# A change to a kernel

A Trainium2 kernel in Tile for eight cores. Each change is traced through the code before it is run; then its result is given, and at the end why.

## The inputs

From the reference program:

~~~python
D_MODEL = 1024
BATCH = 1
SEQ = 512
DEPTH = 2
HEAD_DIM = 64
SC_WIDTH = 512
SC_TAPS = 3
DA_HEADS = 8
DA_WIDTH = DA_HEADS * HEAD_DIM
DA_PAIRS = ((128, 1), (512, 4), (2048, 16))
CC_WIDTH = 512
CC_TAPS = 31
SB_HEADS = 8
SB_WIDTH = SB_HEADS * HEAD_DIM
BLOCK_Q = 128
D_FF = 2816
FFN_TAPS = 3
REL_BUCKETS = 32
REL_MAX_DIST = 2048
EPS = 1e-6
N_EVEN = (DEPTH + 1) // 2
N_ODD = DEPTH // 2
EVEN_IN = 3 * SC_WIDTH + 3 * DA_WIDTH
EVEN_MIX = SC_WIDTH + DA_WIDTH
ODD_IN = 2 * CC_WIDTH + 3 * SB_WIDTH
ODD_MIX = CC_WIDTH + SB_WIDTH
kernel_name = "hybrid_shortconv_dilated_conformer_stickbreak"
_drawn_inputs = setup_float32
def setup_float32(seed: int = 0) -> dict:
    key = jax.random.key(0)
    ks = jax.random.split(key, 20)
    nrm = lambda k, shape, scale: jax.random.normal(k, shape, jnp.float32) * scale
    return {
        "x": nrm(ks[0], (BATCH, SEQ, D_MODEL), 1.0),
        "norm_g": 1.0 + nrm(ks[1], (DEPTH, 4, D_MODEL), 0.05),
        "rel_bias": nrm(ks[2], (REL_BUCKETS, DA_HEADS), 0.5),
        "w_in_even": nrm(ks[3], (N_EVEN, D_MODEL, EVEN_IN), D_MODEL ** -0.5),
        "w_out_even": nrm(ks[4], (N_EVEN, EVEN_MIX, D_MODEL), EVEN_MIX ** -0.5),
        "w_sc": nrm(ks[5], (N_EVEN, SC_TAPS, SC_WIDTH), SC_TAPS ** -0.5),
        "w_in_odd": nrm(ks[6], (N_ODD, D_MODEL, ODD_IN), D_MODEL ** -0.5),
        "w_out_odd": nrm(ks[7], (N_ODD, ODD_MIX, D_MODEL), ODD_MIX ** -0.5),
        "w_cc": nrm(ks[8], (N_ODD, CC_TAPS, CC_WIDTH), CC_TAPS ** -0.5),
        "b_cc": nrm(ks[9], (N_ODD, CC_WIDTH), 0.02),
        "ln_cc_g": 1.0 + nrm(ks[10], (N_ODD, CC_WIDTH), 0.05),
        "ln_cc_b": nrm(ks[11], (N_ODD, CC_WIDTH), 0.02),
        "w_up": nrm(ks[12], (DEPTH, D_MODEL, 2 * D_FF), D_MODEL ** -0.5),
        "w_ffn_conv": nrm(ks[13], (DEPTH, FFN_TAPS, D_FF), FFN_TAPS ** -0.5),
        "b_ffn_conv": nrm(ks[14], (DEPTH, D_FF), 0.02),
        "w_down": nrm(ks[15], (DEPTH, D_FF, D_MODEL), D_FF ** -0.5),
    }
def setup_float32(seed=0):
    import zlib
    import numpy as np
    out = dict(_drawn_inputs(seed))
    spreads = {}
    factors = {'b_cc': 3.66, 'ln_cc_b': 7.483, 'b_ffn_conv': 3.616}
    for name, (base, spread) in spreads.items():
        noise = np.random.default_rng([zlib.crc32(name.encode()), seed]).standard_normal(out[name].shape)
        drawn = base * np.exp(spread * noise) if base else spread * noise
        out[name] = __import__('jax').numpy.asarray(drawn.astype(out[name].dtype))
    for name, factor in factors.items():
        out[name] = (out[name] * factor).astype(out[name].dtype)
    return out
def setup_inputs():
    return {k: jnp.asarray(v).astype(jnp.bfloat16) for k, v in setup_float32(0).items()}
~~~

## The kernel

This version passes the check below.

~~~python
import math
import ml_dtypes
import numpy as np
import concourse.bass as bass
import concourse.tile as tile
from concourse import masks, mybir
BF = mybir.dt.bfloat16
F32 = mybir.dt.float32
ACT = mybir.ActivationFunctionType
ALU = mybir.AluOpType
AX = mybir.AxisListType
GROUPS = [list(range(8))]
P = 128
S = 512
RW = 64
EPS = 1e-6
NEG = -1e30
WT = (128, 128, 96)
def input_shard_spec():
    ax = ("core_a", "core_b", "hbm")
    return {
        "rel_bias": (None, ax),
        "w_sc": (None, None, ax),
        "w_cc": (None, None, ax),
        "b_cc": (None, ax),
        "w_ffn_conv": (None, None, ax),
        "b_ffn_conv": (None, ax),
    }
def _bias_table():
    d = 511 - np.arange(640)
    dd = np.maximum(d, 1).astype(np.float32)
    large = 16 + (np.log(dd / np.float32(16)) / np.float32(math.log(128)) * np.float32(16)).astype(np.int32)
    large = np.minimum(large, 31)
    b = np.where(d < 16, d, large)
    cnt = (d <= 128).astype(int) + (d % 4 == 0) + (d % 16 == 0)
    ok = (d >= 0) & (cnt > 0)
    t = np.zeros((34, 640), np.float32)
    for x in range(640):
        if ok[x]:
            t[b[x], x] = 1.0
            hi = np.float32(ml_dtypes.bfloat16(math.log(cnt[x])))
            t[32, x] = hi
            t[33, x] = math.log(cnt[x]) - hi
        else:
            t[32, x] = NEG
    return t.astype(ml_dtypes.bfloat16)
def kernel(tc: tile.TileContext, ins: dict, outs: list) -> None:
    nc = tc.nc
    V, A, G, T, SY = nc.vector, nc.scalar, nc.gpsimd, nc.tensor, nc.sync
    x_in = ins["x"][0]
    out = outs[0][0]
    pid = SY.partition_id()
    def gate(dma, after):
        tc.add_manual_dep(
            dma.ins,
            after.ins.name,
            mybir.DependencyInfo(mybir.DependencyClass.Sync, mybir.DependencyReason.DATA),
            reason="gate",
        )
    with tc.manual_schedule(), tc.sbuf_pool(name="cst", bufs=1) as cst, tc.sbuf_pool(name="wk", bufs=1) as wk, tc.sbuf_pool(
        name="wbig", bufs=4
    ) as wbig, tc.psum_pool(name="acc", bufs=6) as acc, tc.psum_pool(name="aux", bufs=2) as aux:
        def ps(pool, shape=(P, S), dt=F32):
            return pool.tile(list(shape), dt, tag="b", name="psb")
        early_cm = tc.sbuf_pool(name="early", bufs=1)
        early = early_cm.__enter__()
        xt = []
        for i in range(4):
            t = early.tile([P, 1024], BF, name=f"x{i}")
            SY.dma_start(out=t[:], in_=x_in[i * P : (i + 1) * P, :])
            xt.append(t)
        rb34 = early.tile([34, 1], BF, name="rb34")
        V.memset(rb34[:], 1.0)
        zer = cst.tile([P, S], BF, name="zer")
        V.memset(zer[:], 0.0)
        epst = cst.tile([P, 1], F32, name="epst")
        V.memset(epst[:], EPS)
        scr = cst.tile([P, 1], F32, name="scr")
        gsc = cst.tile([1, 1], BF, name="gsc")
        avg = cst.tile([RW, RW], BF, name="avg")
        V.memset(avg[:], 1.0 / 512)
        rowsB = early.tile([P, P], BF, name="rowsB")
        V.memset(rowsB[:], 0.0)
        G.dma_start(out=rb34[0:32, :], in_=ins["rel_bias"][:, :])
        oh = early.tile([34, 640], BF, name="oh")
        tab = nc.inline_tensor(_bias_table(), name="biastab")
        G.dma_start(out=oh[:], in_=tab[:])
        rowsA = early.tile([8, P], BF, name="rowsA")
        G.dma_start(out=rowsA[:], in_=ins["norm_g"][0, 0].rearrange("(n p) -> n p", p=P))
        def preload(f):
            A.activation(scr[:], epst[:], f)
        preload(ACT.Sqrt)
        wie = early.tile([P, 8, 3, 2, RW], BF, name="wie")
        wsrc = ins["w_in_even"][0].rearrange("(k p) (h m r c) -> p k h m r c", p=P, h=2, m=3, r=8)
        for m in (1, 0, 2):
            for h in (1, 0):
                SY.dma_start(out=wie[:, :, m, h, :], in_=wsrc[:, :, h, m, bass.ds(pid, 1), :].rearrange("p k r c -> p k (r c)"))
        ident = cst.tile([P, P], BF, name="ident")
        masks.make_identity(nc, ident[:])
        flip = cst.tile([P, P], BF, name="flip")
        G.memset(flip[:], 0.0)
        G.affine_select(out=flip[:], in_=flip[:], compare_op=ALU.not_equal, fill=1.0, base=-127, pattern=[[1, P]], channel_multiplier=1)
        wf = ins["w_ffn_conv"]
        bf_ = ins["b_ffn_conv"]
        wcc = ins["w_cc"][0]
        rowl = [
            (rowsB[24:27, 0:64], ins["w_sc"][0]),
            (rowsB[0:6, :], wf[:, :, 0:128].rearrange("l t c -> (l t) c")),
            (rowsB[6:12, :], wf[:, :, 128:256].rearrange("l t c -> (l t) c")),
            (rowsB[12:18, 0:96], wf[:, :, 256:352].rearrange("l t c -> (l t) c")),
            (rowsB[27:42, :].rearrange("i (b c) -> i b c", b=2), wcc[0:30, :].rearrange("(i b) c -> i b c", b=2)),
            (rowsB[42:43, 0:64], wcc[30:31, :]),
        ]
        for t in range(3):
            rowl.append((rowsB[18 + 2 * t : 20 + 2 * t, 0 : WT[t]], bf_[:, t * 128 : t * 128 + WT[t]]))
        for h in range(2):
            rowl.append((rowsB[43:44, h * 64 : h * 64 + 64], ins["b_cc"][:, :]))
        rowl.append((rowsB[44:52, 0:64], ins["ln_cc_g"][0].rearrange("(r c) -> r c", c=64)))
        rowl.append((rowsB[52:60, 0:64], ins["ln_cc_b"][0].rearrange("(r c) -> r c", c=64)))
        for o_, i_ in rowl[:6]:
            G.dma_start(out=o_, in_=i_)
        def warm(tl, n):
            for _ in range(n):
                T.matmul(tl[:, 0:S], lhsT=zer[:, 0:P], rhs=zer[:], start=True, stop=True, skip_group_check=True)
        wz = ps(aux)
        warm(wz, 9)
        gc0 = early.tile([P, 8], BF, name="gc0")
        bp = ps(aux, (P, 5))
        bh = early.tile([P, 10], BF, name="bh")
        bvh = early.tile([10, P], BF, name="bvh")
        bdr = nc.dram_tensor("bias_rows", [2, 640], BF, kind="Internal")
        def bias_mm():
            for c in range(5):
                T.matmul(bp[:, c : c + 1], lhsT=oh[:, c * P : c * P + P], rhs=rb34[:], start=True, stop=True)
        def bias_row():
            V.tensor_copy(bh[:, 0:5], bp[:])
            V.tensor_sub(bh[:, 5:10], bp[:], bh[:, 0:5])
            pt = ps(aux, (P, 2, P), BF)
            T.transpose(pt[0:10, 0], bh[:], ident[:])
            T.transpose(pt[:, 1, 0:8], rowsA[:], ident[0:8, 0:8])
            V.tensor_copy(bvh[:], pt[0:10, 0])
            V.tensor_copy(gc0[:], pt[:, 1, 0:8])
            SY.dma_start(out=bdr.rearrange("h (c p) -> (h c) p", p=P), in_=bvh[:])
        hT = early.tile([P, 8, S], BF, name="hT")
        ss = early.tile([P, 4], F32, name="xss")
        sd = early.tile([P, 4], F32, name="xsd")
        rs = early.tile([P, 4], F32, name="xrs")
        xns, pts = {}, {}
        def square(i):
            if i == 1:
                sq = early.tile([P, 1024], BF, name="xn", bufs=2)
                V.scalar_tensor_tensor(out=sq[:], in0=xt[i][:], scalar=1.0, in1=xt[i][:], op0=ALU.mult, op1=ALU.mult, accum_out=ss[:, i : i + 1])
            else:
                sq = early.tile([P, 1024], BF, name="xsq")
                A.activation(sq[:], xt[i][:], ACT.Square, accum_out=ss[:, i : i + 1])
        def root(i):
            A.activation(sd[:, i : i + 1], ss[:, i : i + 1], ACT.Sqrt, bias=epst[:], scale=1.0 / 1024)
        def xnorm(i):
            V.reciprocal(rs[:, i : i + 1], sd[:, i : i + 1])
            xns[i] = early.tile([P, 1024], BF, name="xn", bufs=2)
            V.tensor_scalar(out=xns[i][:], in0=xt[i][:], scalar1=rs[:, i : i + 1], scalar2=None, op0=ALU.mult)
        def xtrans(i):
            pts[i] = ps(acc, (P, 8, P), BF)
            for k in range(8):
                T.transpose(pts[i][:, k], xns[i][:, k * P : (k + 1) * P], ident[:])
        def fold(m, eng, k0=0, k1=8):
            w = wie[:, k0:k1, m].rearrange("p k h c -> p k (h c)")
            eng.tensor_tensor(w, w, gc0[:, k0:k1].unsqueeze(2).to_broadcast([P, k1 - k0, P]), op=ALU.mult)
        square(0)
        root(0)
        square(1)
        bias_mm()
        square(2)
        root(1)
        root(2)
        square(3)
        root(3)
        xnorm(0)
        xtrans(0)
        warm(wz, 2)
        xnorm(1)
        bias_row()
        xtrans(1)
        warm(wz, 2)
        xnorm(2)
        xtrans(2)
        warm(wz, 2)
        V.tensor_copy(hT[:, :, 0:P], pts[0][:])
        xnorm(3)
        xtrans(3)
        warm(wz, 1)
        V.tensor_copy(hT[:, :, P : 2 * P], pts[1][:])
        A.activation(hT[:, :, 2 * P : 3 * P], pts[2][:], ACT.Copy)
        fold(1, V, 0, 4)
        fold(1, G, 4, 8)
        V.tensor_copy(hT[:, 0:4, 3 * P :], pts[3][:, 0:4])
        A.activation(hT[:, 4:8, 3 * P :], pts[3][:, 4:8], ACT.Copy)
        preload(ACT.Exp)
        fold(0, V)
        for o_, i_ in rowl[6:]:
            G.dma_start(out=o_, in_=i_)
        fold(2, G)
        xo_b = early.tile([P, S], BF, name="xo_b")
        for h in range(2):
            SY.dma_start(out=xo_b[h * 64 : h * 64 + 64, :], in_=x_in[bass.ds(pid * RW, RW), h * 512 : h * 512 + 512])
        MK = cst.tile([P, S], BF, name="MK")
        G.memset(MK[:], 0.0)
        G.affine_select(out=MK[:], in_=MK[:], compare_op=ALU.is_gt, fill=1.0, base=384, pattern=[[-1, S]], channel_multiplier=1)
        xT = cst.tile([P, S], F32, name="xT")
        G.tensor_copy(xT[:], xo_b[:])
        def load_wout(w):
            t = wbig.tile([P, 8, 1024], BF, tag="big", name="wout")
            src = w.rearrange("(h r p) n -> h p r n", h=2, p=64)
            return t, [
                (lambda h=h, q=q: SY.dma_start(out=t[h * 64 : h * 64 + 64, q * 4 : q * 4 + 4], in_=src[h, :, q * 4 : q * 4 + 4]))
                for q in range(2)
                for h in range(2)
            ]
        def load_up(l):
            t = cst.tile([P, 8, 704], BF, name=f"wup{l}")
            src = ins["w_up"][l].rearrange("(k p) n -> p k n", p=P)
            return t, [
                (
                    lambda h=h, q=q: SY.dma_start(
                        out=t[:, q * 4 : q * 4 + 4, h * 352 : h * 352 + 352],
                        in_=src[:, q * 4 : q * 4 + 4, bass.ds(pid * 352 + h * 2816, 352)],
                    )
                )
                for q in range(2)
                for h in range(2)
            ]
        def load_down(l):
            src = ins["w_down"][l].rearrange("(r c) n -> c r n", c=352)
            ts, fs = [], []
            for t in range(3):
                w = wbig.tile([P, 8, 1024], BF, tag="big", name="wdn")
                for q in range(4):
                    fs.append(
                        lambda w=w, t=t, q=q: SY.dma_start(
                            out=w[0 : WT[t], q * 2 : q * 2 + 2], in_=src[t * 128 : t * 128 + WT[t], q * 2 : q * 2 + 2]
                        )
                    )
                ts.append(w)
            return ts, fs
        def issue(fs, after=None):
            for i, f in enumerate(fs):
                d = f()
                if after is not None:
                    gate(d, after)
        def tick(ap):
            return G.tensor_copy(gsc[:], ap)
        wout0, fs = load_wout(ins["w_out_even"][0])
        issue(fs[0:1])
        Wt = cst.tile([P, 2, S], BF, name="Wt")
        for h in range(2):
            SY.dma_start(out=Wt[:, h], in_=bass.AP(tensor=bdr, offset=h * 640, ap=[[1, P], [1, S]]))
        issue(fs[1:])
        gbc = cst.tile([P, 7, S], BF, name="gbc")
        for h in range(2):
            SY.dma_start(
                out=gbc[h * 64 : h * 64 + 64],
                in_=bass.AP(tensor=ins["norm_g"], offset=1024 + h * 512, ap=[[0, 64], [1024, 7], [1, S]]),
            )
        wup = [None, None]
        wup[0], fs = load_up(0)
        issue(fs)
        recv = {}
        def rtile(name, shape):
            recv[name] = cst.tile(shape, BF, name="r_" + name)
        rtile("ev", [P, 8, RW])
        for l in range(2):
            for t in range(3):
                rtile(f"f{l}{t}", [P, 8, RW])
        for b in range(3):
            for q in range(2):
                rtile(f"h{b}{q}", [P, 8, 4, RW])
        rtile("cc", [RW, 8, RW])
        ydr = cst.tile([P, 8, RW], BF, name="r_yd")
        recv["yd"] = ydr
        def rap(n):
            return recv[n][64:128] if n == "yd" else (recv[n][0:96] if n[0] == "f" and n[-1] == "2" else recv[n][:])
        with tc.collective(replica_groups=GROUPS, shared_outs=[rap(n) for n in recv], sems=len(recv)) as cc:
            semof = {n: cc.sems[i] for i, n in enumerate(recv)}
            def a2a(n, src):
                inc = cc.remote_dma_broadcast_einops(rap(n), src, remote_sem=semof[n], rearrange="R p S f -> S p R f")
                cc.wait_inc(semof[n], inc, acquire=[rap(n)])
            def gather(n, src, pat):
                inc = cc.remote_dma_broadcast_einops(rap(n), src, remote_sem=semof[n], repeat=pat)
                cc.wait_inc(semof[n], inc, acquire=[rap(n)])
            def bcn(ap, n=8):
                return ap.unsqueeze(1).to_broadcast([ap.shape[0], n, RW])
            QO = (3, 2, 1, 0)
            pT = [ps(acc) for _ in range(3)]
            sps = {}
            def inproj(m):
                for k in range(8):
                    T.matmul(pT[m][:], lhsT=wie[:, k, m].rearrange("p h c -> p (h c)"), rhs=hT[:, k, :], start=k == 0, stop=k == 7, skip_group_check=True)
            qT = wk.tile([P, S], BF, name="qT")
            kT = wk.tile([P, S], BF, name="kT")
            vT = wk.tile([P, S], BF, name="vT")
            def biasmm(a):
                N = (a + 1) * P
                sps[a] = ps(acc)
                for h in range(2):
                    T.matmul(sps[a][:, :N], lhsT=flip[:], rhs=Wt[:, h, P * (3 - a) :], start=h == 0, stop=False, skip_group_check=True)
            def qk(a, start):
                N = (a + 1) * P
                T.matmul(sps[a][:, :N], lhsT=qT[64:128, a * P : (a + 1) * P], rhs=kT[64:128, :N], start=start, stop=True, skip_group_check=True)
            inproj(1)
            inproj(0)
            V.tensor_copy(kT[64:128], pT[1][64:128])
            gc = wk.tile([RW, S], F32, name="gc", tag="f", bufs=4)
            A.activation(gc[:], pT[1][0:64], ACT.Copy)
            A.activation(qT[64:128], pT[0][64:128], ACT.Copy, scale=0.125)
            gb = wk.tile([RW, S], F32, name="gb", tag="f", bufs=4)
            A.activation(gb[:], pT[0][0:64], ACT.Copy)
            for a in (3, 2, 1):
                biasmm(a)
            colB = cst.tile([P, 64], F32, name="colB")
            pt = ps(aux, (P, P), BF)
            T.transpose(pt[:], rowsB[:], ident[:])
            V.tensor_copy(colB[:], pt[:, 0:64])
            dsc = cst.tile([RW, 3, RW], BF, name="dsc")
            for t in range(3):
                V.tensor_scalar(out=dsc[:, t], in0=ident[0:64, 0:64], scalar1=colB[0:64, 24 + t : 25 + t], scalar2=None, op0=ALU.mult)
            for a in (3, 2, 1):
                qk(a, False)
            biasmm(0)
            qk(0, False)
            inproj(2)
            early_cm.__exit__(None, None, None)
            ysE = wk.tile([P, 8, RW], BF, name="ysE")
            den = wk.tile([P, 4], F32, name="den")
            nmx = wk.tile([P, 4], F32, name="nmx")
            rdn = wk.tile([P, 4], F32, name="rdn")
            prs = {}
            up = wk.tile([RW, 2 + S], BF, name="up")
            for a in QO:
                N = (a + 1) * P
                V.reduce_max(nmx[:, a : a + 1], sps[a][:, :N], axis=AX.X, negate=True)
                prs[a] = wk.tile([P, S], BF, name="pr", bufs=4)
                A.activation(prs[a][:, :N], sps[a][:, :N], ACT.Exp, bias=nmx[:, a : a + 1], accum_out=den[:, a : a + 1])
            A.activation(vT[64:128], pT[2][64:128], ACT.Copy)
            V.memset(up[:, 0:2], 0.0)
            vr = wk.tile([P, 4, RW], BF, name="vr")
            pv = ps(aux, (P, 4, RW), BF)
            oT = ps(aux)
            def pnorm(a):
                N = (a + 1) * P
                V.reciprocal(rdn[:, a : a + 1], den[:, a : a + 1])
                V.tensor_scalar(out=prs[a][:, :N], in0=prs[a][:, :N], scalar1=rdn[:, a : a + 1], scalar2=None, op0=ALU.mult)
            pps, pts = {}, {}
            def ptrans(a, pr):
                pps[a] = ps(acc, (P, 4, P), BF)
                for b in range(a + 1):
                    T.transpose(pps[a][:, b], pr[:, b * P : (b + 1) * P], ident[:])
            def pevac(a, eng):
                pts[a] = wk.tile([P, 4, P], BF, name="pTs", bufs=4)
                if eng is A:
                    A.activation(pts[a][:, : a + 1], pps[a][:, : a + 1], ACT.Copy)
                else:
                    V.tensor_copy(pts[a][:, : a + 1], pps[a][:, : a + 1])
            def pv_mm(a, oT, vr):
                for b in range(a + 1):
                    T.matmul(oT[64:128, a * P : a * P + P], lhsT=vr[:, b], rhs=pts[a][:, b], start=b == 0, stop=b == a, skip_group_check=True)
            pnorm(3)
            pnorm(2)
            pnorm(1)
            pnorm(0)
            V.tensor_tensor(up[:, 2:], pT[2][0:64], gc[:], op=ALU.mult)
            ptrans(3, prs[3])
            ptrans(2, prs[2])
            for b in range(4):
                T.transpose(pv[:, b], vT[64:128, b * P : (b + 1) * P], ident[64:128, 64:128])
            pevac(3, A)
            V.tensor_copy(vr[:], pv[:])
            ptrans(1, prs[1])
            ptrans(0, prs[0])
            pevac(2, V)
            pevac(1, A)
            pevac(0, V)
            cps = ps(acc)
            for t in range(3):
                T.matmul(cps[0:64, :], lhsT=dsc[:, t], rhs=up[:, t : t + S], start=t == 0, stop=t == 2)
            V.tensor_tensor(ysE[0:64].rearrange("p s f -> p (s f)"), cps[0:64, :], gb[:], op=ALU.mult)
            for a in QO:
                pv_mm(a, oT, vr)
            A.activation(ysE[64:128].rearrange("p s f -> p (s f)"), oT[64:128, :], ACT.Copy)
            a2a("ev", ysE[:])
            preload(ACT.Sqrt)
            pair = cst.tile([P, P], F32, name="pair")
            for a in range(2):
                for b in range(2):
                    G.tensor_copy(pair[a * 64 : a * 64 + 64, b * 64 : b * 64 + 64], ident[a * 64 : a * 64 + 64, a * 64 : a * 64 + 64])
            ge = tick(recv["ev"][0:1, 7, 0:1])
            dff = cst.tile([P, 6, P], BF, name="dff")
            G.tensor_tensor(dff[:], ident[:].unsqueeze(1).to_broadcast([P, 6, P]), colB[:, 12:18].unsqueeze(2).to_broadcast([P, 6, P]), op=ALU.mult)
            late_cm = tc.sbuf_pool(name="late", bufs=1, reuse_waits="tile")
            late = late_cm.__enter__()
            wdn = [None, None]
            wdn[0], fd = load_down(0)
            issue(fd[0:4], ge)
            mixE = ps(aux)
            warm(mixE, 6)
            def rowproj(items, mix=None):
                if mix is None:
                    mix = ps(aux)
                n_k = len(items)
                for i, (l, w) in enumerate(items):
                    for h in range(2):
                        T.matmul(mix[h * 64 : h * 64 + 64, :], lhsT=l, rhs=w[:, h * 512 : h * 512 + 512], start=i == 0, stop=i == n_k - 1, skip_group_check=True)
                return mix
            def rstd(ssv, n):
                sp = ps(aux, (P, 1))
                for i in range(n):
                    T.matmul(sp[:], lhsT=pair[:], rhs=ssv[:, i : i + 1], start=i == 0, stop=i == n - 1)
                sdv = wk.tile([P, 1], F32, name="sd", bufs=4)
                A.activation(sdv[:], sp[:], ACT.Sqrt, bias=epst[:], scale=1.0 / 1024)
                rsv = wk.tile([P, 1], F32, name="rs", bufs=4)
                V.reciprocal(rsv[:], sdv[:])
                return rsv
            def norm_res(mix, j, b, nxt_act):
                wz = ps(acc)
                if b is not None:
                    warm(wz, 2)
                sq = wk.tile([P, S], BF, name="nsq", bufs=2)
                ssv = wk.tile([P, 2], F32, name="ssv", bufs=4)
                A.activation(sq[:], mix[:], ACT.Square, accum_out=ssv[:, 0:1])
                tg = wk.tile([P, S], F32, name="tg", tag="f", bufs=4)
                V.tensor_tensor(tg[:], mix[:], gbc[:, j - 1], op=ALU.mult)
                rsv = rstd(ssv, 1)
                if b is None:
                    xf = []
                    for h in range(2):
                        c = slice(h * 256, h * 256 + 256)
                        xf.append(late.tile([P, 256], BF, name=f"xf{h}"))
                        V.scalar_tensor_tensor(out=xf[h][:], in0=tg[:, c], scalar=rsv[:], in1=xT[:, c], op0=ALU.mult, op1=ALU.add)
                    return xf
                warm(wz, 5)
                ss2 = wk.tile([P, 2], F32, name="ssv", bufs=4)
                for h in range(2):
                    c = slice(h * 256, h * 256 + 256)
                    V.scalar_tensor_tensor(out=xT[:, c], in0=tg[:, c], scalar=rsv[:], in1=xT[:, c], op0=ALU.mult, op1=ALU.add)
                    A.activation(sq[:, c], xT[:, c], ACT.Square, accum_out=ss2[:, h : h + 1])
                xg = wk.tile([P, S], F32, name="xg", tag="f", bufs=4)
                V.tensor_tensor(xg[:], xT[:], gbc[:, j], op=ALU.mult)
                rs2 = rstd(ss2, 2)
                warm(wz, 3)
                hh = wk.tile([P, S], BF, name="hh", bufs=2)
                hs = wk.tile([P, 2, 4, RW], BF, name="hs", bufs=2)
                pth = []
                for q in range(2):
                    c = slice(q * 256, q * 256 + 256)
                    V.tensor_scalar(out=hh[:, c], in0=xg[:, c], scalar1=rs2[:], scalar2=None, op0=ALU.mult)
                    pt = ps(acc, (P, 2, P), BF)
                    pth.append(pt)
                    for j2 in range(2):
                        T.transpose(pt[:, j2], hh[:, q * 256 + j2 * P : q * 256 + j2 * P + P], ident[:])
                    dst = hs[:, q].rearrange("p a f -> p (a f)")
                    if q == 0:
                        V.tensor_copy(dst, pt[:].rearrange("p a f -> p (a f)"))
                    else:
                        A.activation(dst, pt[:].rearrange("p a f -> p (a f)"), ACT.Copy)
                    gather(f"h{b}{q}", hs[:, q], "R p k f -> S p R k f")
                preload(nxt_act)
                warm(wz, 6)
                return tick(recv[f"h{b}1"][0:1, 7, 3, 0:1])
            def hrhs(b, k):
                h, j = k // 4, k % 4
                return recv[f"h{b}{j // 2}"][:, :, (j % 2) * 2 + h, :]
            KP = ((0, 4, 1, 5), (2, 6, 3, 7))
            mix = rowproj([(recv["ev"][:, r], wout0[:, r]) for r in range(8)], mixE)
            gh = norm_res(mix, 1, 0, ACT.Silu)
            issue(fd[4:], gh)
            dcc = cst.tile([P, 16, RW], BF, name="dcc")
            for h in range(2):
                sl = slice(h * 64, h * 64 + 64)
                G.tensor_tensor(dcc[sl], ident[sl, sl].unsqueeze(1).to_broadcast([64, 16, RW]), colB[sl, 27:43].unsqueeze(2).to_broadcast([64, 16, RW]), op=ALU.mult)
            def ffn(l, b):
                w = wup[l]
                tl = {}
                for g in range(2):
                    for t in range(3):
                        tl[t, g] = ps(acc)
                def mm(t, g, ks):
                    c0 = g * 352 + t * 128
                    for k in ks:
                        m_ = T.matmul(tl[t, g][0 : WT[t], :], lhsT=w[:, k, c0 : c0 + WT[t]], rhs=hrhs(b, k), start=k == 0, stop=k == 7, skip_group_check=True)
                    return m_
                for g in range(2):
                    for t in range(3):
                        mm(t, g, KP[0])
                cps = []
                for t in range(3):
                    mm(t, 0, KP[1])
                    wdt = WT[t]
                    g_ = tl[t, 0]
                    if t < 2:
                        cv = wk.tile([P, S], F32, name="cv", bufs=2)
                        def tap(i):
                            return colB[:, t * 6 + l * 3 + i : t * 6 + l * 3 + i + 1]
                        V.tensor_scalar(out=cv[:], in0=g_[:], scalar1=tap(2), scalar2=None, op0=ALU.mult)
                        V.scalar_tensor_tensor(out=cv[:, 1:], in0=g_[:, : S - 1], scalar=tap(1), in1=cv[:, 1:], op0=ALU.mult, op1=ALU.add)
                        V.scalar_tensor_tensor(out=cv[:, 2:], in0=g_[:, : S - 2], scalar=tap(0), in1=cv[:, 2:], op0=ALU.mult, op1=ALU.add)
                        cps.append(cv)
                    else:
                        gp = wk.tile([P, 2 + S], BF, name="gp", bufs=1)
                        V.memset(gp[:, 0:2], 0.0)
                        A.activation(gp[0:wdt, 2:], g_[0:wdt, :], ACT.Copy)
                def silu(t, cp):
                    wdt = WT[t]
                    sl = wk.tile([P, S], F32, name="sl", tag="f", bufs=4)
                    A.activation(sl[0:wdt], cp[0:wdt, :], ACT.Silu, bias=colB[0:wdt, 18 + 2 * t + l : 19 + 2 * t + l])
                    return sl
                def conv(t):
                    wdt = WT[t]
                    cp = ps(acc)
                    for tap in range(3):
                        T.matmul(cp[0:wdt, :], lhsT=dff[0:wdt, l * 3 + tap, 0:wdt], rhs=gp[0:wdt, tap : tap + S], start=tap == 0, stop=tap == 2)
                    return cp
                def fin_t(t, sl):
                    wdt = WT[t]
                    at = wk.tile([P, 8, RW], BF, name="at", bufs=3)
                    V.tensor_tensor(at[0:wdt].rearrange("p s f -> p (s f)"), tl[t, 1][0:wdt, :], sl[0:wdt], op=ALU.mult)
                    a2a(f"f{l}{t}", at[0:wdt])
                mm(0, 1, KP[1])
                fin_t(0, silu(0, cps[0]))
                mm(1, 1, KP[1])
                cp2 = conv(2)
                sl2 = silu(2, cp2)
                fin_t(1, silu(1, cps[1]))
                mm(2, 1, KP[1])
                preload(ACT.Sqrt)
                fin_t(2, sl2)
                wd = wdn[l]
                mix = rowproj([(recv[f"f{l}{t}"][0 : WT[t], r], wd[t][0 : WT[t], r]) for t in range(3) for r in range(8)])
                return mix, tick(recv[f"f{l}2"][0:1, 7, 0:1])
            mix, gf = ffn(0, 0)
            wio = late.tile([P, 8, 5, RW], BF, name="wio")
            wsrc = ins["w_in_odd"][0].rearrange("(k p) (j r c) -> p k j r c", p=P, j=5, r=8)
            fi = []
            for j, pos in ((0, 0), (1, 1), (2, 2), (3, 3), (4, 4)):
                fi.append(lambda j=j, pos=pos: SY.dma_start(out=wio[:, :, pos], in_=wsrc[:, :, j, bass.ds(pid, 1), :].rearrange("p k r c -> p k (r c)")))
            wout1, fw = load_wout(ins["w_out_odd"][0])
            wup[1], fu = load_up(1)
            wdn[1], fd = load_down(1)
            issue(fi + fw[0:2], gf)
            gh = norm_res(mix, 3, 1, ACT.Sigmoid)
            issue(fw[2:] + fu, gh)
            pO = [ps(acc) for _ in range(2)]
            pV = ps(acc)
            for ks in KP:
                for m in range(2):
                    for k in ks:
                        T.matmul(pO[m][:], lhsT=wio[:, k, 2 * m : 2 * m + 2].rearrange("p h c -> p (h c)"), rhs=hrhs(1, k), start=k == 0, stop=k == 7, skip_group_check=True)
                for k in ks:
                    for h in range(2):
                        T.matmul(pV[h * 64 : h * 64 + 64, 0:256], lhsT=wio[:, k, 4], rhs=hrhs(1, k)[:, h * 4 : h * 4 + 4], start=k == 0, stop=k == 7, skip_group_check=True)
            sg = late.tile([RW, S], F32, name="sg", bufs=1)
            A.activation(sg[:], pO[0][64:128], ACT.Sigmoid)
            G2 = late.tile([P, S + 30], BF, name="G2")
            V.memset(G2[0:64, 0:30], 0.0)
            V.memset(G2[64:128, 0:29], 0.0)
            V.memset(G2[64:128, 541:542], 0.0)
            V.tensor_tensor(G2[0:64, 30:542], pO[0][0:64], sg[:], op=ALU.mult)
            V.tensor_copy(G2[64:128, 29:541], G2[0:64, 30:542])
            A.activation(qT[64:128], pO[1][0:64], ACT.Copy, scale=0.125)
            A.activation(kT[64:128], pO[1][64:128], ACT.Copy)
            ysC = late.tile([RW, 8, RW], BF, name="ysC")
            ysD = late.tile([P, 8, RW], BF, name="ysD")
            sps = {}
            for a in QO:
                sps[a] = ps(acc)
            cps = ps(acc)
            def conv_cc(i0, i1):
                for i in range(i0, i1):
                    for h in range(2):
                        T.matmul(cps[h * 64 : h * 64 + 64, 0:256], lhsT=dcc[:, i], rhs=G2[:, 2 * i + h * 256 : 2 * i + h * 256 + 256], start=i == 0, stop=i == 15, skip_group_check=True)
            conv_cc(0, 7)
            qk(3, True)
            qk(2, True)
            conv_cc(7, 16)
            qk(1, True)
            qk(0, True)
            rr, Cs, prs = {}, {}, {}
            def sig(a):
                N = (a + 1) * P
                rr[a] = late.tile([P, S], F32, name="r", bufs=4)
                A.activation(rr[a][:, :N], sps[a][:, :N], ACT.Sigmoid, scale=-1.0)
            def scan(a):
                N = (a + 1) * P
                Cs[a] = C = late.tile([P, S + 1], F32, name="C", bufs=4)
                V.memset(C[:, N : N + 1], 1.0)
                u0 = P * (3 - a)
                rev = slice(u0 + N - 1, u0 - 1 if u0 else None, -1)
                V.tensor_tensor_scan(out=C[:, N - 1 :: -1], data0=rr[a][:, N - 1 :: -1], data1=MK[:, rev], initial=1.0, op0=ALU.mult, op1=ALU.max)
            def diff(a, eng):
                N = (a + 1) * P
                prs[a] = wk.tile([P, S], BF, name="pr", bufs=4)
                eng.tensor_tensor(prs[a][:, :N], Cs[a][:, 1 : N + 1], Cs[a][:, 0:N], op=ALU.subtract)
            sig(3)
            sig(2)
            scan(3)
            diff(3, V)
            for h in range(2):
                A.activation(ysC[:, h * 4 : h * 4 + 4].rearrange("p s f -> p (s f)"), cps[h * 64 : h * 64 + 64, 0:256], ACT.Identity, bias=colB[h * 64 : h * 64 + 64, 43:44])
            a2a("cc", ysC[:])
            sig(1)
            sig(0)
            vT1 = late.tile([P, 256], BF, name="vT1")
            A.activation(vT1[:], pV[:, 0:256], ACT.Copy)
            pv = ps(aux, (P, 2, P), BF)
            for b in range(2):
                T.transpose(pv[:, b], vT1[:, b * P : (b + 1) * P], ident[:])
            vr1 = late.tile([P, 4, RW], BF, name="vr1")
            A.activation(vr1[:].rearrange("p (h b) c -> p b h c", h=2), pv[:].rearrange("p b (h c) -> p b h c", h=2), ACT.Copy)
            oT = ps(aux)
            scan(2)
            diff(2, V)
            scan(1)
            diff(1, V)
            ptrans(3, prs[3])
            pevac(3, A)
            ptrans(2, prs[2])
            pevac(2, A)
            preload(ACT.Sqrt)
            ptrans(1, prs[1])
            scan(0)
            diff(0, V)
            yc = recv["cc"]
            mp = ps(acc, (P, RW))
            for r_ in range(8):
                gcc = T.matmul(mp[0:64, :], lhsT=avg[:], rhs=yc[:, r_], start=r_ == 0, stop=r_ == 7)
            issue(fd[0:1], gcc)
            ptrans(0, prs[0])
            pv_mm(3, oT, vr1)
            pv_mm(2, oT, vr1)
            pevac(1, A)
            A.activation(ysD[64:128, 4:8].rearrange("p s f -> p (s f)"), oT[64:128, 256:512], ACT.Copy)
            dd = late.tile([RW, 8, RW], F32, name="dd", bufs=1)
            dsq = late.tile([RW, 8, RW], BF, name="dsq")
            vp = ps(acc, (P, RW))
            pv_mm(1, oT, vr1)
            for h in range(2):
                c = slice(h * 4, h * 4 + 4)
                V.tensor_tensor(dd[:, c], yc[:, c], bcn(mp[0:64, :], 4), op=ALU.subtract)
                A.activation(dsq[:, c], dd[:, c], ACT.Square)
                for r_ in range(h * 4, h * 4 + 4):
                    T.matmul(vp[0:64, :], lhsT=avg[:], rhs=dsq[:, r_], start=r_ == 0, stop=r_ == 7)
            pevac(0, V)
            pv_mm(0, oT, vr1)
            lsd = late.tile([RW, RW], F32, name="lsd")
            A.activation(lsd[:], vp[0:64, :], ACT.Sqrt, bias=epst[0:64])
            preload(ACT.Silu)
            def bcc(c0, h):
                return colB[0:64, c0 + h * 4 : c0 + h * 4 + 4].unsqueeze(2).to_broadcast([RW, 4, RW])
            HS = (slice(0, 4), slice(4, 8))
            V.tensor_copy(ysD[64:128, 0:4].rearrange("p s f -> p (s f)"), oT[64:128, 0:256])
            a2a("yd", ysD[64:128])
            for h in range(2):
                V.tensor_tensor(dd[:, HS[h]], dd[:, HS[h]], bcc(44, h), op=ALU.mult)
            mixO = ps(aux)
            warm(mixO, 5)
            lrs = late.tile([RW, RW], F32, name="lrs")
            V.reciprocal(lrs[:], lsd[:])
            gyd = tick(ydr[64:65, 7, 0:1])
            issue(fd[1:5], gyd)
            for h in range(2):
                V.tensor_tensor(dd[:, HS[h]], dd[:, HS[h]], bcn(lrs[:], 4), op=ALU.mult)
            for h in range(2):
                V.tensor_tensor(dd[:, HS[h]], dd[:, HS[h]], bcc(52, h), op=ALU.add)
                A.activation(ydr[0:64, HS[h]], dd[:, HS[h]], ACT.Silu)
            preload(ACT.Sqrt)
            mix = rowproj([(ydr[:, r], wout1[:, r]) for r in range(8)], mixO)
            gh = norm_res(mix, 5, 2, ACT.Silu)
            issue(fd[5:], gh)
            mix, _ = ffn(1, 2)
            xf = norm_res(mix, 7, None, None)
        fin = wbig.tile([P, 2, 8, 512], BF, tag="big", name="fin")
        with tc.collective(replica_groups=GROUPS, shared_outs=[fin[:, h, :, 0:256] for h in range(2)], sems=2) as c2:
            for h in range(2):
                inc = c2.remote_dma_broadcast_einops(fin[:, h, :, 0:256], xf[h][:], remote_sem=c2.sems[h], repeat="R p f -> S p R f")
                c2.wait_inc(c2.sems[h], inc, acquire=[fin[:, h, :, 0:256]])
        for h in range(2):
            for q in range(2):
                c0 = q * 512 + h * 256
                SY.dma_start(
                    out=out.rearrange("(r p) n -> p r n", p=64)[:, :, c0 : c0 + 256],
                    in_=fin[q * 64 : q * 64 + 64, h, :, 0:256],
                )
        late_cm.__exit__(None, None, None)
~~~

## The check

Each version is built for the chip and then run in the instruction-level simulator with its race detector on. The run must end, and the outputs must be finite and agree with the reference within bounds. A version can fail by a data race, a semaphore race, a deadlock, NaN or inf, wrong values, a read of memory that it has not written, or a refusal by the build. The simulator fills memory that was never written with NaN and refuses most reads of bytes that still belong to an earlier tile. Tile gives a tile its slot at its first write; tiles of one tag take their slots in the order in which the code first writes them, while other ready work may be reordered; a deadlock over slots is found when the kernel is built.

## Change 1, to the kernel above

~~~diff
--- before.py
+++ after.py
@@ -132,14 +132,16 @@
         def bias_mm():
             for c in range(5):
                 T.matmul(bp[:, c : c + 1], lhsT=oh[:, c * P : c * P + P], rhs=rb34[:], start=True, stop=True)
+        def gain_col():
+            pt = ps(acc, (P, 8), BF)
+            T.transpose(pt[:], rowsA[:], ident[0:8, 0:8])
+            V.tensor_copy(gc0[:], pt[:])
         def bias_row():
             V.tensor_copy(bh[:, 0:5], bp[:])
             V.tensor_sub(bh[:, 5:10], bp[:], bh[:, 0:5])
-            pt = ps(aux, (P, 2, P), BF)
+            pt = ps(aux, (P, 1, P), BF)
             T.transpose(pt[0:10, 0], bh[:], ident[:])
-            T.transpose(pt[:, 1, 0:8], rowsA[:], ident[0:8, 0:8])
             V.tensor_copy(bvh[:], pt[0:10, 0])
-            V.tensor_copy(gc0[:], pt[:, 1, 0:8])
             SY.dma_start(out=bdr.rearrange("h (c p) -> (h c) p", p=P), in_=bvh[:])
         hT = early.tile([P, 8, S], BF, name="hT")
         ss = early.tile([P, 4], F32, name="xss")
@@ -148,7 +150,7 @@
         xns, pts = {}, {}
         def square(i):
             if i == 1:
-                sq = early.tile([P, 1024], BF, name="xn", bufs=2)
+                sq = early.tile([P, 1024], BF, name="xn", bufs=3)
                 V.scalar_tensor_tensor(out=sq[:], in0=xt[i][:], scalar=1.0, in1=xt[i][:], op0=ALU.mult, op1=ALU.mult, accum_out=ss[:, i : i + 1])
             else:
                 sq = early.tile([P, 1024], BF, name="xsq")
@@ -157,7 +159,7 @@
             A.activation(sd[:, i : i + 1], ss[:, i : i + 1], ACT.Sqrt, bias=epst[:], scale=1.0 / 1024)
         def xnorm(i):
             V.reciprocal(rs[:, i : i + 1], sd[:, i : i + 1])
-            xns[i] = early.tile([P, 1024], BF, name="xn", bufs=2)
+            xns[i] = early.tile([P, 1024], BF, name="xn", bufs=3)
             V.tensor_scalar(out=xns[i][:], in0=xt[i][:], scalar1=rs[:, i : i + 1], scalar2=None, op0=ALU.mult)
         def xtrans(i):
             pts[i] = ps(acc, (P, 8, P), BF)
@@ -178,23 +180,22 @@
         xnorm(0)
         xtrans(0)
         warm(wz, 2)
+        gain_col()
         xnorm(1)
+        xtrans(1)
+        warm(wz, 1)
+        xnorm(2)
+        V.tensor_copy(hT[:, :, 0:P], pts[0][:])
+        A.activation(hT[:, :, P : 2 * P], pts[1][:], ACT.Copy)
+        xtrans(2)
+        warm(wz, 1)
+        xnorm(3)
         bias_row()
-        xtrans(1)
+        xtrans(3)
         warm(wz, 2)
-        xnorm(2)
-        xtrans(2)
-        warm(wz, 2)
-        V.tensor_copy(hT[:, :, 0:P], pts[0][:])
-        xnorm(3)
-        xtrans(3)
-        warm(wz, 1)
-        V.tensor_copy(hT[:, :, P : 2 * P], pts[1][:])
+        fold(1, G)
         A.activation(hT[:, :, 2 * P : 3 * P], pts[2][:], ACT.Copy)
-        fold(1, V, 0, 4)
-        fold(1, G, 4, 8)
-        V.tensor_copy(hT[:, 0:4, 3 * P :], pts[3][:, 0:4])
-        A.activation(hT[:, 4:8, 3 * P :], pts[3][:, 4:8], ACT.Copy)
+        V.tensor_copy(hT[:, :, 3 * P :], pts[3][:])
         preload(ACT.Exp)
         fold(0, V)
         for o_, i_ in rowl[6:]:
@@ -364,10 +365,10 @@
                 for b in range(a + 1):
                     T.matmul(oT[64:128, a * P : a * P + P], lhsT=vr[:, b], rhs=pts[a][:, b], start=b == 0, stop=b == a, skip_group_check=True)
             pnorm(3)
+            V.tensor_tensor(up[:, 2:], pT[2][0:64], gc[:], op=ALU.mult)
             pnorm(2)
             pnorm(1)
             pnorm(0)
-            V.tensor_tensor(up[:, 2:], pT[2][0:64], gc[:], op=ALU.mult)
             ptrans(3, prs[3])
             ptrans(2, prs[2])
             for b in range(4):
@@ -380,10 +381,11 @@
             pevac(1, A)
             pevac(0, V)
             cps = ps(acc)
+            pv_mm(3, oT, vr)
             for t in range(3):
                 T.matmul(cps[0:64, :], lhsT=dsc[:, t], rhs=up[:, t : t + S], start=t == 0, stop=t == 2)
             V.tensor_tensor(ysE[0:64].rearrange("p s f -> p (s f)"), cps[0:64, :], gb[:], op=ALU.mult)
-            for a in QO:
+            for a in (2, 1, 0):
                 pv_mm(a, oT, vr)
             A.activation(ysE[64:128].rearrange("p s f -> p (s f)"), oT[64:128, :], ACT.Copy)
             a2a("ev", ysE[:])
@@ -490,23 +492,24 @@
                 for g in range(2):
                     for t in range(3):
                         mm(t, g, KP[0])
-                cps = []
+                cvs = []
+                def tap(t, i):
+                    return colB[:, t * 6 + l * 3 + i : t * 6 + l * 3 + i + 1]
+                def taps(t):
+                    g_, cv = tl[t, 0], cvs[t]
+                    V.scalar_tensor_tensor(out=cv[:, 1:], in0=g_[:, : S - 1], scalar=tap(t, 1), in1=cv[:, 1:], op0=ALU.mult, op1=ALU.add)
+                    V.scalar_tensor_tensor(out=cv[:, 2:], in0=g_[:, : S - 2], scalar=tap(t, 0), in1=cv[:, 2:], op0=ALU.mult, op1=ALU.add)
                 for t in range(3):
                     mm(t, 0, KP[1])
-                    wdt = WT[t]
                     g_ = tl[t, 0]
                     if t < 2:
                         cv = wk.tile([P, S], F32, name="cv", bufs=2)
-                        def tap(i):
-                            return colB[:, t * 6 + l * 3 + i : t * 6 + l * 3 + i + 1]
-                        V.tensor_scalar(out=cv[:], in0=g_[:], scalar1=tap(2), scalar2=None, op0=ALU.mult)
-                        V.scalar_tensor_tensor(out=cv[:, 1:], in0=g_[:, : S - 1], scalar=tap(1), in1=cv[:, 1:], op0=ALU.mult, op1=ALU.add)
-                        V.scalar_tensor_tensor(out=cv[:, 2:], in0=g_[:, : S - 2], scalar=tap(0), in1=cv[:, 2:], op0=ALU.mult, op1=ALU.add)
-                        cps.append(cv)
+                        A.activation(cv[:], g_[:], ACT.Copy, scale=tap(t, 2))
+                        cvs.append(cv)
                     else:
                         gp = wk.tile([P, 2 + S], BF, name="gp", bufs=1)
                         V.memset(gp[:, 0:2], 0.0)
-                        A.activation(gp[0:wdt, 2:], g_[0:wdt, :], ACT.Copy)
+                        A.activation(gp[0 : WT[2], 2:], g_[0 : WT[2], :], ACT.Copy)
                 def silu(t, cp):
                     wdt = WT[t]
                     sl = wk.tile([P, S], F32, name="sl", tag="f", bufs=4)
@@ -514,7 +517,7 @@
                     return sl
                 def conv(t):
                     wdt = WT[t]
-                    cp = ps(acc)
+                    cp = ps(aux)
                     for tap in range(3):
                         T.matmul(cp[0:wdt, :], lhsT=dff[0:wdt, l * 3 + tap, 0:wdt], rhs=gp[0:wdt, tap : tap + S], start=tap == 0, stop=tap == 2)
                     return cp
@@ -524,11 +527,15 @@
                     V.tensor_tensor(at[0:wdt].rearrange("p s f -> p (s f)"), tl[t, 1][0:wdt, :], sl[0:wdt], op=ALU.mult)
                     a2a(f"f{l}{t}", at[0:wdt])
                 mm(0, 1, KP[1])
-                fin_t(0, silu(0, cps[0]))
+                taps(0)
+                sl0 = silu(0, cvs[0])
+                taps(1)
+                fin_t(0, sl0)
                 mm(1, 1, KP[1])
                 cp2 = conv(2)
+                sl1 = silu(1, cvs[1])
                 sl2 = silu(2, cp2)
-                fin_t(1, silu(1, cps[1]))
+                fin_t(1, sl1)
                 mm(2, 1, KP[1])
                 preload(ACT.Sqrt)
                 fin_t(2, sl2)
@@ -546,7 +553,7 @@
             wdn[1], fd = load_down(1)
             issue(fi + fw[0:2], gf)
             gh = norm_res(mix, 3, 1, ACT.Sigmoid)
-            issue(fw[2:] + fu, gh)
+            issue(fw[2:] + fu[0:3], gh)
             pO = [ps(acc) for _ in range(2)]
             pV = ps(acc)
             for ks in KP:
@@ -582,6 +589,8 @@
             conv_cc(7, 16)
             qk(1, True)
             qk(0, True)
+            mixO = ps(aux)
+            warm(mixO, 2)
             rr, Cs, prs = {}, {}, {}
             def sig(a):
                 N = (a + 1) * P
@@ -615,56 +624,56 @@
             vr1 = late.tile([P, 4, RW], BF, name="vr1")
             A.activation(vr1[:].rearrange("p (h b) c -> p b h c", h=2), pv[:].rearrange("p b (h c) -> p b h c", h=2), ACT.Copy)
             oT = ps(aux)
+            preload(ACT.Sqrt)
             scan(2)
-            diff(2, V)
+            diff(2, G)
             scan(1)
-            diff(1, V)
+            diff(1, G)
+            scan(0)
+            diff(0, G)
             ptrans(3, prs[3])
-            pevac(3, A)
-            ptrans(2, prs[2])
-            pevac(2, A)
-            preload(ACT.Sqrt)
-            ptrans(1, prs[1])
-            scan(0)
-            diff(0, V)
+            pevac(3, V)
+            warm(mixO, 2)
             yc = recv["cc"]
             mp = ps(acc, (P, RW))
             for r_ in range(8):
                 gcc = T.matmul(mp[0:64, :], lhsT=avg[:], rhs=yc[:, r_], start=r_ == 0, stop=r_ == 7)
-            issue(fd[0:1], gcc)
-            ptrans(0, prs[0])
+            issue(fu[3:], gcc)
             pv_mm(3, oT, vr1)
-            pv_mm(2, oT, vr1)
-            pevac(1, A)
-            A.activation(ysD[64:128, 4:8].rearrange("p s f -> p (s f)"), oT[64:128, 256:512], ACT.Copy)
+            ptrans(2, prs[2])
             dd = late.tile([RW, 8, RW], F32, name="dd", bufs=1)
             dsq = late.tile([RW, 8, RW], BF, name="dsq")
             vp = ps(acc, (P, RW))
-            pv_mm(1, oT, vr1)
             for h in range(2):
                 c = slice(h * 4, h * 4 + 4)
                 V.tensor_tensor(dd[:, c], yc[:, c], bcn(mp[0:64, :], 4), op=ALU.subtract)
                 A.activation(dsq[:, c], dd[:, c], ACT.Square)
-                for r_ in range(h * 4, h * 4 + 4):
-                    T.matmul(vp[0:64, :], lhsT=avg[:], rhs=dsq[:, r_], start=r_ == 0, stop=r_ == 7)
+            pevac(2, V)
+            ptrans(1, prs[1])
+            ptrans(0, prs[0])
+            pevac(1, V)
             pevac(0, V)
+            for r_ in range(8):
+                T.matmul(vp[0:64, :], lhsT=avg[:], rhs=dsq[:, r_], start=r_ == 0, stop=r_ == 7)
+            pv_mm(2, oT, vr1)
+            A.activation(ysD[64:128, 4:8].rearrange("p s f -> p (s f)"), oT[64:128, 256:512], ACT.Copy)
+            pv_mm(1, oT, vr1)
             pv_mm(0, oT, vr1)
             lsd = late.tile([RW, RW], F32, name="lsd")
             A.activation(lsd[:], vp[0:64, :], ACT.Sqrt, bias=epst[0:64])
             preload(ACT.Silu)
+            V.tensor_copy(ysD[64:128, 0:4].rearrange("p s f -> p (s f)"), oT[64:128, 0:256])
+            a2a("yd", ysD[64:128])
             def bcc(c0, h):
                 return colB[0:64, c0 + h * 4 : c0 + h * 4 + 4].unsqueeze(2).to_broadcast([RW, 4, RW])
             HS = (slice(0, 4), slice(4, 8))
-            V.tensor_copy(ysD[64:128, 0:4].rearrange("p s f -> p (s f)"), oT[64:128, 0:256])
-            a2a("yd", ysD[64:128])
             for h in range(2):
                 V.tensor_tensor(dd[:, HS[h]], dd[:, HS[h]], bcc(44, h), op=ALU.mult)
-            mixO = ps(aux)
-            warm(mixO, 5)
+            warm(mixO, 6)
             lrs = late.tile([RW, RW], F32, name="lrs")
             V.reciprocal(lrs[:], lsd[:])
             gyd = tick(ydr[64:65, 7, 0:1])
-            issue(fd[1:5], gyd)
+            issue(fd[0:5], gyd)
             for h in range(2):
                 V.tensor_tensor(dd[:, HS[h]], dd[:, HS[h]], bcn(lrs[:], 4), op=ALU.mult)
             for h in range(2):
~~~

### Trace

1. Hunks in order.
- `gain_col` takes the `rowsA` transpose out of `bias_row` into its own `ps(acc, (P, 8), BF)`; `bias_row`'s `pt` shrinks to `(P, 1, P)`.
- Tag `xn` goes from `bufs=2` to `bufs=3`.
- The prologue is reordered: the hT block 1 copy goes to A, block 3 wholly to V, and `fold(1, G)` is whole.
- The `up` product moves after `pnorm(3)`; `pv_mm(3, oT, vr)` moves before the short conv.
- FFN: tap 2 becomes an ACT Copy with a per-partition scale, `taps(t)` is split out, `conv` takes its bank from aux, and silu 1 precedes silu 2.
- `fu[3:]` moves behind `gcc`; `fd[0:5]` moves behind `gyd`.
- Odd layer: `mixO` is allocated early, `diff(2..0)` go to G, evacuations go to V, and the layernorm and PV matmuls are reordered.

2. `gain_col`. Is `gc0` written before its readers? `V.tensor_copy(gc0[:], pt[:])` is emitted before `fold(1, G)`, `fold(0, V)` and `fold(2, G)`. The transpose maps [8,128] to [128,8] in bf16 with unit step and even count, so every pair is an aligned PSUM word. The VectorE read of bf16 PSUM is legal. In `bias_row`, `pt[0:10, 0]` stays in range, and its writer and its one reader both use that slice. Nothing reads the removed `pt[:, 1]`.

3. PSUM slots in the prologue. acc first writes run pts0, gain, pts1, pts2, pts3: five of six. In aux, `wz` stays live through the last `warm(wz, 2)`, `bp` is the second slot, and `pt` needs one more. `V.tensor_sub(bh[:, 5:10], bp[:], ...)` is `bp`'s last read and precedes the transpose, so `pt` gets that slot. V runs xnorm(2), hT block 0, xnorm(3), then `bias_row`; T runs xtrans(2), warm, the bh transpose, xtrans(3). No wait points backward.

4. `xn` rotation: sq1, xn0 and xn1 fill three slots. xn2 takes sq1's slot, whose writer is done; xn3 waits on xtrans(0), which precedes it on T. hT columns 0:128 (V), 128:256 (A), 256:384 (A) and 384:512 (V) cover all of S for all 8 k.

5. Space, since 2 KiB is added and the total may be close. In bytes per partition, padded to 32:
- cst: zer 1024, small 96, avg 128, ident and flip 512, MK 1024, xT 2048, wup 22528, Wt 2048, gbc 7168, recv 33792, colB 256, dsc 384, pair 512, dff 1536, dcc 2048. Sum 75104.
- wk: q/k/v 3072, f 8192, ysE 1024, den/nmx/rdn 96, pr 4096, up 1056, vr 512, pTs 4096, sd/rs/ssv 384, nsq 2048, hh 2048, hs 2048, cv 4096, gp 1056, at 3072. Sum 36896.
- wbig: 65536. Base 177536.
- early: xt 8192, rb34 32, rowsB 256, oh 1280, rowsA 256, wie 6144, gc0 and bh 64, bvh 256, hT 8192, stats 96, xn 6144, xsq 2048, xo_b 1024. Sum 33984.
- late: wio 5120, sg 2048, G2 1088, ysC and ysD 2048, r 8192, C 8320, vT1 and vr1 1024, dd 2048, dsq 1024, lsd and lrs 512, xf 1024. Sum 32448.

The peak is 177536 + 33984 = 211520. The Trainium skill's SBUF page gives about 208 KiB usable. It fits with about 1,300 bytes left; a small unseen reserve would still have room.

6. Even attention. `up[:, 2:]` reads `pT[2][0:64]` and `gc`, both written earlier, with one PSUM input. `pv_mm(3, oT, vr)` needs `pevac(3, A)` and `V.tensor_copy(vr[:], pv[:])`, both earlier. Could an open group be broken by the interleaved conv? `cps` is another bank, and group a=3 runs b=0..3 to its end first. Each later a-group clears bits only, and its columns are disjoint.

7. FFN operands. `A.activation(cv[:], g_[:], ACT.Copy, scale=tap(t, 2))` has a [128,1] fp32 SBUF scale, and the ScalarE page allows per-partition pointer scales; there is no pointer bias. For t=0, l=0 the column is 2; for t=1, l=1 it is 11; both lie in colB's 64. `tap` inside `conv` is that function's own loop variable, so the outer function is not overwritten. `cvs[t]` exists for t=0 and 1, the only `taps` and `silu` calls on it. `taps` writes in place with `in1` at the same address as `out`.

8. FFN order. A: cv0, cv1, gp, silu0, silu1, silu2. V: gp memset, taps0, taps1, fin0, fin1, fin2. silu0 waits taps0; fin0 waits silu0 and `mm(0, 1, KP[1])`; silu2 waits `conv(2)`, which waits gp. `sl` allocations 0, 1, 2 fit the four `f` slots. This is acyclic. The six `tl` tiles hold all of acc, and `cp` now takes an aux slot, where the previous `mix` and `sp` tiles have had their last reads. `rowproj` then takes the other or a freed one.

9. Loads. `fu` has four entries, with `fu[0:3]` and `fu[3:]` covering each once. `fd[0:5]` and `fd[5:]` cover twelve. `gcc` is bound before `issue(fu[3:], gcc)`. `wup[1]` is read only in `ffn(1, 2)`, emitted later. `gcc` depends on "cc", sent before any of these loads, so no core waits on its own later work.

10. Early `mixO`. aux first writes now run mixO, pv, oT, sp. Does oT find a slot while mixO stays live? `pv`'s last read is the `vr1` copy, emitted before pv_mm(3). A strict rotation would put oT on mixO's slot and deadlock, but step 3's case of live `wz` beside `bp` then `pt` shows the freed slot is used. Tile's notes also say a free pool. `sp` in `norm_res` then follows oT's last read into ysD. `rowproj` starts with `start=i == 0`, so warm's zeros do not matter.

11. acc in the odd layer. First writes run pps3, mp, pps2, pps1, pps0, vp: six. The sps, cps and pV readers (`sig`, ysC, vT1) all precede on A. pps3 is evacuated too. T waits only on V and A work that does not need later T work: `pevac(2, V)` sits behind the two subtractions, which need mp, already issued. vp's eight matmuls follow pps0 on T and need dsq on A, which needs only those subtractions.

12. `diff(a, G)` reads two SBUF slices of C and writes bf16 `pr`, with no PSUM operand, so it is legal on GpSimd. Columns 0..N are written by the scan and by `V.memset(C[:, N : N + 1], 1.0)`. Four `pr` and four `C` slots serve four tiles. Each G diff reads V output only, and Tile orders that pair. If G also waits for "cc", every core has already emitted that send, so no ring forms.

13. oT bank: A reads columns 256:512 after pv_mm(2) while pv_mm(1) wants the same bank. Tile serialises same-bank pairs of two engines. The V copy of columns 0:256 follows pv_mm(0). Both ysD halves are written before `a2a("yd", ...)`. The Sqrt preload follows all Sigmoids, and Square and Copy have no table demand.

14. Weighing: no fault was found. The riskiest access is oT's slot beside live `mixO`, closed by the `vr1` copy as pv's last read. The next is the margin of about 1,300 bytes. The forecast is a pass.

Verdict before the run: it passes the check (chance of passing: 85 in 100).

### Result

The version passed the check.

## Why change 1 passed

A near version deadlocked:

~~~text
concourse.bass_interp.DeadlockException: Deadlock detected!
Tile psb_214 (needed by I-215, InstMatmult from kernel.py::137) is waiting for a slot of tag 'b' of pool 'aux' (bufs=2); all of that tag's slots are held by psb_165, psb_176.
If the tiles on a line above must be live at the same time, raise bufs= for their tag or give some of them another tag.
Core 0, ins I-216, InstTensorCopy from kernel.py::138 deadlocked waiting for instruction I-215, InstMatmult from kernel.py::137 to complete in instruction I-216
Core 0, ins I-217, InstReciprocal from kernel.py::161 deadlocked waiting for instruction I-216, InstTensorCopy from kernel.py::138 to start in instruction I-217
[cut]
~~~

From that version to this one:

~~~diff
--- before.py
+++ after.py
@@ -134,5 +134,5 @@
                 T.matmul(bp[:, c : c + 1], lhsT=oh[:, c * P : c * P + P], rhs=rb34[:], start=True, stop=True)
         def gain_col():
-            pt = ps(aux, (P, 8), BF)
+            pt = ps(acc, (P, 8), BF)
             T.transpose(pt[:], rowsA[:], ident[0:8, 0:8])
             V.tensor_copy(gc0[:], pt[:])
~~~

The riskiest place is the bank that `gain_col` takes between `xtrans(0)` and `xnorm(1)`. At that point both aux slots are live. `wz` is still written by later `warm(wz, ...)` calls. `bp` keeps its slot until `V.tensor_sub(bh[:, 5:10], bp[:], bh[:, 0:5])` in `bias_row`, which now follows `xnorm(3)` on V.

The line that keeps it right is `pt = ps(acc, (P, 8), BF)`: acc has six slots and only `pts[0]` has been written there, so the transpose waits for no slot.

The near version has `ps(aux, (P, 8), BF)`. Its message says psb_214, needed by I-215 (the transpose), waits while psb_165 and psb_176 hold both slots; by the code these are `wz` and `bp`, the only aux tiles written before it. I-216, the copy into `gc0`, waits for I-215, and I-217, the reciprocal of `xnorm(1)`, waits behind I-216 on V. The reads that would free `bp` are later on that same queue, so the ring closes.

The rule comes from the message and the code: a slot is freed only after its tile's last access, and, with the queues in written order under `tc.manual_schedule`, at least one holder's last access must not be queued behind the waiter or its consumer. A deadlock over slots is found when the kernel is built, so no program reaches a chip.

The trace in hindsight. The forecast was right. Step 3 decided it: acc holds `pts[0]`, the gain tile and three more, five of six, while `wz` and `bp` fill aux. It did not say that aux would have deadlocked for the gain tile.

Step 11 is false at "T waits only on V and A work": `ptrans(2, prs[2])`, `ptrans(1, prs[1])` and `ptrans(0, prs[0])` read tiles that `diff(a, G)` writes on Pool, and the `mp` matmuls read `recv["cc"]`, so they also wait for its arriving count.

Step 5's sums recount to 211520, which leaves about 1,300 bytes. Step 9's "sent before any of these loads" holds for `fu[3:]` and `fd` only, since `fu[0:3]` is emitted before `a2a("cc", ysC[:])`. Step 10 (a freed slot is reused, not a strict rotation) had support: in the kernel before the change, the `pt` of `bias_row` already takes an aux slot while `wz` stays live, and that kernel passes. Step 12 left "If G also waits" open: `cc.wait_inc` as called here executes nothing and holds no engine; this core's later accesses of `recv["cc"]` wait for the count, and the diffs on G make none, so they do not. The pass settles step 10's slot doubt and the space doubt.

To carry over. When a change moves a PSUM tile's first write earlier, list the tiles of that pool then live, and check that the last accesses which free a slot are not queued behind this tile's own writer or consumer on the same engine.
